# A change to a kernel

A Trainium2 kernel in Tile for eight cores. Each change is traced through the code before it is run; then its result is given, and at the end why.

## The inputs

From the reference program:

~~~python
D_MODEL = 2048
BATCH = 1
SEQ = 256
DEPTH = 2
HEAD_DIM = 128
GRID_W = 64
Q_BLOCK = 128
ROPE_THETA = 10000.0
EPS = 1e-6
A_HEADS = 4
A_KV_HEADS = 2
B_HEADS = 4
B_NOPE = 128
B_ROPE = 64
B_V = HEAD_DIM
B_Q_RANK = 384
B_KV_RANK = 256
C_HEADS = 4
C_KV_HEADS = 2
WINDOW = 128
D_HEADS = 4
D_HALF = HEAD_DIM // 2
N_BUCKETS = 32
MAX_DISTANCE = 128
N_BIAS_HEADS = C_HEADS + D_HEADS
D_FF = 4 * D_MODEL
N_MOD = 6
SPLIT_SIZES = (A_HEADS * HEAD_DIM, A_KV_HEADS * HEAD_DIM, A_KV_HEADS * HEAD_DIM,
               B_Q_RANK, B_KV_RANK, B_ROPE,
               C_HEADS * HEAD_DIM, C_KV_HEADS * HEAD_DIM, C_KV_HEADS * HEAD_DIM,
               D_HEADS * HEAD_DIM, D_HEADS * HEAD_DIM, D_HEADS * HEAD_DIM)
IN_COLS = sum(SPLIT_SIZES)
SPLIT_POINTS = tuple(int(v) for v in np.cumsum(SPLIT_SIZES)[:-1])
MIX_WIDTH = (A_HEADS + B_HEADS + C_HEADS + D_HEADS) * HEAD_DIM
kernel_name = 'hybrid_parallel_head_group_encoder'
_drawn_inputs = setup_float32
def setup_float32(seed: int = 0) -> dict:
    key = jax.random.key(0)
    ks = jax.random.split(key, 21)
    def nrm(k, shape, scale):
        return jax.random.normal(k, shape, jnp.float32) * scale
    def gain(k, shape):
        return 1.0 + 0.02 * jax.random.normal(k, shape, jnp.float32)
    return {
        'x': nrm(ks[0], (BATCH, SEQ, D_MODEL), 1.0),
        'c': nrm(ks[1], (BATCH, D_MODEL), 1.0),
        'w_ada': nrm(ks[2], (DEPTH, D_MODEL, N_MOD * D_MODEL), 0.5 * D_MODEL ** -0.5),
        'b_ada': nrm(ks[3], (DEPTH, N_MOD * D_MODEL), 0.02),
        'norm1': gain(ks[4], (DEPTH, D_MODEL)),
        'w_in': nrm(ks[5], (DEPTH, D_MODEL, IN_COLS), D_MODEL ** -0.5),
        'a_q_norm': gain(ks[6], (DEPTH, HEAD_DIM)),
        'a_k_norm': gain(ks[7], (DEPTH, HEAD_DIM)),
        'b_q_norm': gain(ks[8], (DEPTH, B_Q_RANK)),
        'b_kv_norm': gain(ks[9], (DEPTH, B_KV_RANK)),
        'b_w_uq': nrm(ks[10], (DEPTH, B_Q_RANK, B_HEADS * (B_NOPE + B_ROPE)), B_Q_RANK ** -0.5),
        'b_w_ukv': nrm(ks[11], (DEPTH, B_KV_RANK, B_HEADS * (B_NOPE + B_V)), B_KV_RANK ** -0.5),
        'c_sink': nrm(ks[12], (DEPTH, C_HEADS), 1.0),
        'd_lambda': nrm(ks[13], (DEPTH, 4, D_HALF), 0.1),
        'd_sub_norm': gain(ks[14], (DEPTH, HEAD_DIM)),
        'w_out': nrm(ks[15], (DEPTH, MIX_WIDTH, D_MODEL), MIX_WIDTH ** -0.5),
        'norm2': gain(ks[16], (DEPTH, D_MODEL)),
        'w_ff1': nrm(ks[17], (DEPTH, D_MODEL, D_FF), D_MODEL ** -0.5),
        'w_ff2': nrm(ks[18], (DEPTH, D_FF, D_MODEL), D_FF ** -0.5),
        'rel_bias': nrm(ks[19], (N_BUCKETS, N_BIAS_HEADS), 0.5),
        'final_norm': gain(ks[20], (D_MODEL,)),
    }
def setup_float32(seed=0):
    import zlib
    import numpy as np
    out = dict(_drawn_inputs(seed))
    spreads = {}
    factors = {'norm1': 8.0,
     'a_q_norm': 8.0,
     'a_k_norm': 8.0,
     'b_q_norm': 8.0,
     'b_kv_norm': 8.0,
     'b_w_uq': 2.945,
     'c_sink': 8.0,
     'd_lambda': 8.0,
     'd_sub_norm': 8.0,
     'norm2': 4.598,
     'final_norm': 2.866}
    for name, (base, spread) in spreads.items():
        noise = np.random.default_rng([zlib.crc32(name.encode()), seed]).standard_normal(out[name].shape)
        drawn = base * np.exp(spread * noise) if base else spread * noise
        out[name] = __import__('jax').numpy.asarray(drawn.astype(out[name].dtype))
    for name, factor in factors.items():
        out[name] = (out[name] * factor).astype(out[name].dtype)
    return out
def setup_inputs():
    return {k: jnp.asarray(v).astype(jnp.bfloat16) for k, v in setup_float32(0).items()}
~~~

## The kernel

This version passes the check below. Parts that the changes do not touch are left out, as marked.

~~~python
import math
import contextlib
import ml_dtypes
import numpy as np
import concourse.bass as bass
import concourse.tile as tile
from concourse import mybir
F32 = mybir.dt.float32
BF = mybir.dt.bfloat16
FH = mybir.dt.float16
AF = mybir.ActivationFunctionType
ALU = mybir.AluOpType
AX = mybir.AxisListType
ET = mybir.EngineType
MUL, ADD, SUB, MAX = ALU.mult, ALU.add, ALU.subtract, ALU.max
GROUPS = [list(range(8))]
RANK = ("core_a", "core_b", "hbm")
EPS = 1e-6
RING = 9
DEPTH = 3
NEG = -1.0e30
def input_shard_spec():
    return {
        "x": (None, None, RANK),
        "w_out": (None, None, RANK),
        "w_ff1": (None, None, RANK),
        "w_ff2": (None, RANK, None),
    }
def _bucket(rel):
    starts = [0, 1, 2, 3, 4, 5, 6, 7, 8, 12, 16, 23, 32, 46, 64, 91]
    n = abs(rel)
    b = max(i for i, s in enumerate(starts) if n >= s)
    return b + (16 if rel > 0 else 0)
# ... lines 34 to 43 left out
    def ang(pos):
        a = pos.astype(np.float32)[:, None] * inv[None, :]
        return np.concatenate([a, a], 1).T
    axial = np.concatenate([ang(tok // 64), ang(tok % 64)], 0)
    seq = np.concatenate([ang(tok), ang(tok)], 0)
    rope = np.stack([np.stack([np.cos(a), np.sin(a)], 1) for a in (axial, seq)]).astype(np.float32)
# ... lines 50 to 55 left out
    return oh.astype(b16), mask.astype(b16), rope, rot, np.eye(128, dtype=np.float32)
def kernel(tc, ins, outs):
    nc = tc.nc
    V, S, T, G, SP = nc.vector, nc.scalar, nc.tensor, nc.gpsimd, nc.sync
    out = outs[0]
    oh_np, mask_np, rope_np, rot_np, eye_np = _consts()
    oh_d = nc.inline_tensor(oh_np, name="onehot")
    mask_d = nc.inline_tensor(mask_np, name="maskrow")
    rope_d = nc.inline_tensor(rope_np, name="ropetab")
    rot_d = nc.inline_tensor(rot_np, name="rotmat")
    eye_d = nc.inline_tensor(eye_np, name="eyemat")
    scratch = nc.dram_tensor("bias_scratch", [2, 128, 512], BF)
    idx = {
        ET.PE: T.snap(T.partition_id() >> 1),
        ET.DVE: V.snap(V.partition_id() >> 1),
        ET.Activation: S.snap(S.partition_id() >> 1),
    }
    sp_pid = SP.snap(SP.partition_id())
    sp_type = SP.snap(sp_pid >> 1)
    sp_sub = SP.snap(sp_pid & 1)
    gp_pid = G.snap(G.partition_id())
    es = contextlib.ExitStack()
    with es:
        const = es.enter_context(tc.sbuf_pool(name="const", bufs=1))
# ... lines 80 to 84 left out
        tmp = es.enter_context(tc.sbuf_pool(name="tmp", bufs=3))
# ... lines 86 to 88 left out
        sp_ = es.enter_context(tc.psum_pool(name="spp", bufs=2))
        pp = es.enter_context(tc.psum_pool(name="pp", bufs=1))
        S.preload_act_table_set("natural_log_exp_and_others")
        identf = const.tile([128, 128], F32, name="identf")
        S.dma_start(out=identf[:], in_=eye_d[:, :])
        xin = const.tile([128, 2, 256], BF, name="xin")
        S.dma_start(out=xin[:], in_=ins["x"][0].rearrange("(t p) f -> p t f", p=128))
        PB = const.tile([32, 128], BF, name="PB")
        S.dma_start(out=PB[0:16, :], in_=ins["c"][0].rearrange("(k p) -> k p", p=128))
        S.dma_start(out=PB[16:18, :], in_=ins["a_q_norm"][:, :])
        S.dma_start(out=PB[18:20, :], in_=ins["a_k_norm"][:, :])
        S.dma_start(out=PB[20:26, :], in_=ins["b_q_norm"].rearrange("l (k p) -> (l k) p", p=128))
        S.dma_start(out=PB[26:30, :], in_=ins["b_kv_norm"].rearrange("l (k p) -> (l k) p", p=128))
        S.dma_start(out=PB[30:32, :], in_=ins["d_sub_norm"][:, :])
        PA = const.tile([32, 256], BF, name="PA")
        G.dma_start(out=PA[0:12, :], in_=ins["b_ada"].rearrange("l (m f) -> (l m) f", m=6)[:, bass.ds(gp_pid * 256, 256)])
        G.dma_start(out=PA[12:14, :], in_=ins["norm1"][:, bass.ds(gp_pid * 256, 256)])
        G.dma_start(out=PA[14:16, :], in_=ins["norm2"][:, bass.ds(gp_pid * 256, 256)])
        G.dma_start(out=PA[16:17, :], in_=ins["final_norm"].rearrange("(o f) -> o f", o=1)[:, bass.ds(gp_pid * 256, 256)])
        rb = const.tile([33, 2], BF, name="rb")
        G.dma_start(out=rb[0:32, :], in_=ins["rel_bias"][:, bass.ds((gp_pid & 3) * 2, 2)])
        G.dma_start(out=rb[32:33, :], in_=mask_d[:, bass.ds((gp_pid & 3) * 2, 2)])
        ohb = const.tile([33, 512], BF, name="ohb")
        G.dma_start(out=ohb[:], in_=oh_d[:, :])
        rotf = const.tile([128, 128], F32, name="rotf")
        G.dma_start(out=rotf[:], in_=rot_d[:, :])
        rope = const.tile([128, 2, 256], F32, name="rope")
        G.dma_start(out=rope[:], in_=rope_d[bass.ds((gp_pid >> 1) & 1, 1), :, :, :].rearrange("o p c t -> (o p) c t"))
        dl = const.tile([128, 2, 4, 64], BF, name="dl")
        G.dma_start(out=dl[:].rearrange("p a b c -> p (a b c)"), in_=ins["d_lambda"].rearrange("l a b -> (l a b)").partition_broadcast(128))
        csk = const.tile([128, 2, 2], BF, name="csk")
        for l in range(2):
            G.dma_start(out=csk[:, l, :], in_=ins["c_sink"][l, bass.ds((gp_pid & 1) * 2, 2)].partition_broadcast(128))
        hist = []
        def wdma(dst, src):
            i = SP.dma_start(out=dst, in_=src)
            if len(hist) >= DEPTH:
                tc.add_manual_dep(i.ins, hist[-DEPTH].ins.name, mybir.DependencyInfo(mybir.DependencyClass.Sync, mybir.DependencyReason.DATA), reason="pace")
            hist.append(i)
            return i
# ... lines 129 to 135 left out
        def load_ada(l, m):
            t = ring.tile([128, 16, 256], BF, name="wslot")
            src = ins["w_ada"][l].rearrange("(k p) n -> p k n", p=128)
            for h in range(2):
                wdma(t[:, h * 8:h * 8 + 8, :], src[:, h * 8:h * 8 + 8, bass.ds(sp_pid * 256 + m * 2048, 256)])
            adaT[l][m] = t
        def load_win(l):
            t = win_pool.tile([128, 16, 768], BF, name="win")
            uq = win_pool.tile([128, 3, 384], BF, name="uq")
            ukv = win_pool.tile([128, 2, 512], BF, name="ukv")
            wiT[l], uqT[l], ukvT[l] = t, uq, ukv
            src = ins["w_in"][l].rearrange("(k p) n -> p k n", p=128)
            def ld(dst, so, n):
                sl = bass.ds(so, n) if not isinstance(so, int) else slice(so, so + n)
                for h in range(2):
                    SP.dma_start(out=t[:, h * 8:h * 8 + 8, dst:dst + n], in_=src[:, h * 8:h * 8 + 8, sl])
            for arm in tc.Switch({ET.SP: sp_type}, 4):
                if arm == 0 or arm == 2:
                    b0 = 0 if arm == 0 else 1728
                    ld(256, b0 + 512 + sp_sub * 128, 128)
                    ld(0, b0 + sp_sub * 256, 256)
                    ld(384, b0 + 768 + sp_sub * 128, 128)
                elif arm == 1:
                    ld(384, 1408, 256)
                    ld(640, 1664, 64)
                    ld(704, 1664, 64)
                    SP.dma_start(out=ukv[:], in_=ins["b_w_ukv"][l].rearrange("(k p) n -> p k n", p=128)[:, :, bass.ds(sp_sub * 512, 512)])
                    ld(0, 1024, 384)
                    us = ins["b_w_uq"][l].rearrange("(k p) n -> p k n", p=128)
                    for hd in range(2):
                        SP.dma_start(out=uq[:, :, hd * 128:hd * 128 + 128], in_=us[:, :, bass.ds(sp_sub * 384 + hd * 192, 128)])
                        SP.dma_start(out=uq[:, :, 256 + hd * 64:320 + hd * 64], in_=us[:, :, bass.ds(sp_sub * 384 + hd * 192 + 128, 64)])
                else:
                    for c in (1, 0, 2):
                        ld(256 * c, 2752 + 512 * c + sp_sub * 256, 256)
        def load_wout(l):
            t = ring.tile([128, 16, 256], BF, name="wslot")
            src = ins["w_out"][l].rearrange("(k p) n -> p k n", p=128)
            for h in range(2):
                wdma(t[:, h * 8:h * 8 + 8, :], src[:, h * 8:h * 8 + 8, :])
            woT[l] = t
        def load_ff1(l):
            src = ins["w_ff1"][l].rearrange("(k p) n -> p k n", p=128)
            for c in range(4):
                t = ring.tile([128, 16, 256], BF, name="wslot")
                for h in range(2):
                    wdma(t[:, h * 8:h * 8 + 8, :], src[:, h * 8:h * 8 + 8, c * 256:c * 256 + 256])
                f1T[l][c] = t
        def load_ff2(l):
            src = ins["w_ff2"][l].rearrange("(k p) n -> p k n", p=128)
            for c in range(4):
                t = ring.tile([128, 8, 512], BF, name="wslot")
                for h in range(2):
                    wdma(t[:, h * 4:h * 4 + 4, :], src[:, h * 4:h * 4 + 4, c * 512:c * 512 + 512])
                f2T[l][c] = t
# ... lines 191 to 193 left out
        ident = const.tile([128, 128], BF, name="ident")
        V.tensor_copy(ident[:], identf[:])
        identh = const.tile([128, 128], FH, name="identh")
        V.tensor_copy(identh[:], identf[:])
        onesf = const.tile([128, 128], F32, name="onesf")
        V.memset(onesf[:], 1.0)
        epsc = const.tile([128, 1], F32, name="epsc")
        V.memset(epsc[:], EPS)
        def tok_sumsq(xt):
            sq = tmp.tile([128, 2, 128], F32, name="sq")
            S.activation(sq[:], xt[:], AF.Square)
            ps = pp.tile([128, 1], F32, name="mp")
            for j in range(2):
                T.matmul(ps[:], lhsT=sq[:, j, :], rhs=onesf[:, 0:1], start=(j == 0), stop=(j == 1))
            return ps
        def put_pair(dst, ps):
            V.tensor_copy(dst[:, 0:1], ps[:])
            V.tensor_tensor(dst[:, 1:2], ps[:], dst[:, 0:1], SUB)
        def logms(src, dst):
            V.tensor_reduce(dst, src, axis=AX.XY, op=ADD)
            S.activation(dst, dst, AF.Ln, bias=epsc[:], scale=1.0 / 2048)
        def row_of(col, name, pool):
            dg = tmp.tile([128, 128], F32, name="diag")
            V.tensor_scalar(dg[:], identf[:], col, None, MUL)
            ps = sp_.tile([128, 128], F32, name="sp")
            T.matmul(ps[:], lhsT=onesf[:], rhs=dg[:], start=True, stop=True)
            o = pool.tile([128, 128], F32, name=name)
            V.tensor_copy(o[:], ps[:])
            return o
        xs = []
        st_pay = const.tile([128, 4], BF, name="st_pay")
        for t in range(2):
            xt = xp.tile([128, 2, 128], F32, name=f"x{t}")
            pt_ = sp_.tile([128, 2, 128], BF, name="sp")
# ... lines 228 to 232 left out
        st_all = const.tile([128, 8, 4], BF, name="st_all")
# ... lines 234 to 236 left out
        pbT_ps = pp.tile([128, 32], BF, name="mp")
        T.transpose(pbT_ps[:], PB[:], ident[0:32, 0:32])
        pbc = const.tile([128, 32], F32, name="pbc")
        V.tensor_copy(pbc[:], pbT_ps[:])
        e = sm.tile([128, 16], F32, name="silu_e")
# ... lines 242 to 244 left out
        cs = const.tile([128, 16, 2], BF, name="cs")
# ... lines 246 to 248 left out
        pac = const.tile([128, 2, 17], F32, name="pac")
        for j in range(2):
            pa_ps = pp.tile([128, 17], BF, name="mp")
            T.transpose(pa_ps[:], PA[0:17, j * 128:j * 128 + 128], ident[0:17, 0:17])
            V.tensor_copy(pac[:, j, :], pa_ps[:])
        lm0 = const.tile([128, 2], F32, name="lm0")
        rs0 = []
        for t in range(2):
            logms(st_all[:, :, 2 * t:2 * t + 2], lm0[:, t:t + 1])
            r0 = sm.tile([128, 1], F32, name="r0")
            S.activation(r0[:], lm0[:, t:t + 1], AF.Exp, scale=-0.5)
            rs0.append(row_of(r0[:], f"rs0_{t}", const))
        def ada(l, m):
            ps = pp.tile([128, 2, 2], F32, name="mp")
            w = adaT[l][m]
            for j in range(2):
                for k in range(16):
                    T.matmul(ps[:, j, :], lhsT=w[:, k, j * 128:j * 128 + 128], rhs=cs[:, k, :], start=(k == 0), stop=(k == 15))
            o = const.tile([128, 2], F32, name=f"mod{l}_{m}")
            V.tensor_reduce(o[:], ps[:], axis=AX.X, op=ADD)
            V.tensor_tensor(o[:], o[:], pac[:, :, l * 6 + m], ADD)
            return o
        def gain(l, m, ncol):
            s = ada(l, m)
            g = const.tile([128, 2], F32, name=f"gain{l}_{m}")
            V.scalar_tensor_tensor(g[:], s[:], 1.0, pac[:, :, ncol], ADD, MUL)
            return g
        def send(cc, i, dst, src, **pat):
            inc = cc.remote_dma_broadcast_einops(dst[:], src[:], remote_sem=cc.sems[i], **pat)
            cc.wait_inc(cc.sems[i], inc, acquire=[dst[:]])
        AG = dict(repeat="R p f -> S p R f")
        A2A = dict(rearrange="R p S f -> S p R f")
        def gbuf(t):
            return ex.tile([128, 8, 260], FH, name=f"g{t}")
        def norm_payload(t, xt, g, shift):
            w = 129 if t == 0 else 128
            pay = ex.tile([128, 260], FH, name=f"pay{t}")
            ps = tok_sumsq(xt)
            for j in range(2):
                V.scalar_tensor_tensor(pay[:, j * w:j * w + 128], xt[:, j, :], g[:, j:j + 1], rs0[t][:], MUL, MUL)
                if t == 0:
                    V.tensor_copy(pay[:, j * w + 128:j * w + 129], shift[:, j:j + 1])
            put_pair(pay[:, 258:260].bitcast(BF), ps)
            if t == 1:
                V.memset(pay[:, 256:258], 0.0)
            return pay
        def ratio(t, gt):
            c = sm.tile([128, 1], F32, name="lr")
            logms(gt[:, :, 258:260].bitcast(BF), c[:])
            V.tensor_tensor(c[:], c[:], lm0[:, t:t + 1], SUB)
            S.activation(c[:], c[:], AF.Exp, scale=-0.5)
            return c
        def zmm(ps, gt, t, lhs, exact=False):
            w = 129 if (t == 0 and not exact) else 128
            for k in range(16):
                o = (k % 2) * w
                T.matmul(ps[:, 0:w], lhsT=lhs(k), rhs=gt[:, k // 2, o:o + w], start=(k == 0), stop=(k == 15))
        class Proj:
            def __init__(self, l, gts):
                self.l, self.gts, self.rows, self.bias = l, gts, {}, {}
            def __call__(self, t, c, out_, scale=1.0, eng="act"):
                w = wiT[self.l]
                ps = zp.tile([128, 512], F32, name="z")
# ... lines 312 to 320 left out
                if t == 0:
                    b = sm.tile([128, 1], F32, name=f"zb{c}")
                    V.tensor_scalar(b[:], ps[:, 128:129], scale, None, MUL)
                    self.bias[c] = b
                z = tmp.tile([128, 128], F32, name="zt")
# ... lines 326 to 328 left out
                else:
                    V.tensor_scalar(out_, z[:], scale, self.bias[c][:], MUL, ADD)
        held = {}
        def hold():
            held.clear()
            for i in (0, 1, 2):
                held[i] = act.tile([128, 256], F32, name=f"f{i}")
            for i in (9, 10, 11, 12):
                held[i] = act.tile([128, 128], F32, name=f"f{i}")
            held["v"] = act.tile([128, 2, 2, 128], FH, name="vtok")
            held["c"] = act.tile([128, 8], F32, name="cols")
        def fa(i, w=256):
            return held[i] if i in held else act.tile([128, w], F32, name=f"f{i}")
        def hc(i):
            return held["c"][:, i:i + 1]
        def tr_tok(src, dst):
            ps = sp_.tile([128, 128], FH, name="sp")
            T.transpose(ps[:], src, identh[:])
            V.tensor_copy(dst, ps[:])
        def squares(srcs):
            sqs = []
            for s in srcs:
                q = tmp.tile([128, 128], F32, name="sqa")
                S.activation(q[:], s, AF.Square)
                sqs.append(q)
            return sqs
        def norm_row(srcs, n):
            ps = sp_.tile([128, 128], F32, name="sp")
            sqs = squares(srcs)
            for i, q in enumerate(sqs):
                T.matmul(ps[:], lhsT=onesf[:], rhs=q[:], start=(i == 0), stop=(i == len(sqs) - 1))
            rn = tmp.tile([128, 128], F32, name="rn")
            S.activation(rn[:], ps[:], AF.Ln, bias=epsc[:], scale=1.0 / n)
            S.activation(rn[:], rn[:], AF.Exp, scale=-0.5)
            return rn
        def norm_col(srcs, n, post, c):
            ps = pp.tile([128, 1], F32, name="mp")
            sqs = squares(srcs)
            for i, q in enumerate(sqs):
                T.matmul(ps[:], lhsT=q[:], rhs=onesf[:, 0:1], start=(i == 0), stop=(i == len(sqs) - 1))
            S.activation(c, ps[:], AF.Ln, bias=epsc[:], scale=1.0 / n)
            S.activation(c, c, AF.Exp, scale=-0.5)
            V.tensor_scalar(c, c, post, None, MUL)
            return c
        def rope_mix(src, t, cos, rmat):
            sl = slice(t * 128, t * 128 + 128)
            ps = sp_.tile([128, 128], F32, name="sp")
            T.matmul(ps[:], lhsT=rmat, rhs=src, start=True, stop=True)
            a = tmp.tile([128, 128], F32, name="ra")
            b = tmp.tile([128, 128], F32, name="rb_")
            V.tensor_tensor(a[:], src, cos[:, sl], MUL)
            V.tensor_tensor(b[:], ps[:], rope[:, 1, sl], MUL)
            return a, b
        def softmax(src, n, scale, sink=None):
            mx = sm.tile([128, n], F32, name=f"mx{n}")
# ... lines 384 to 387 left out
            nm = sm.tile([128, n], F32, name=f"nm{n}")
            V.tensor_scalar(nm[:], mx[:], scale, -1.0, MUL, MUL)
            p = tmp.tile([128, n, 256], FH, name=f"p{n}")
            su = sm.tile([128, n], F32, name=f"su{n}")
            for i in range(n):
                S.activation(p[:, i, :], src[i], AF.Exp, bias=nm[:, i:i + 1], scale=scale, accum_out=su[:, i:i + 1])
            if sink is not None:
                e_ = sm.tile([128, 1], F32, name="es")
# ... lines 396 to 399 left out
        def pv(p, n, diags, v):
            ps = lp.tile([128, 512], F32, name="lg")
            for kb in range(2):
                for i in range(n):
                    T.matmul(ps[:, kb * 128:kb * 128 + 128], lhsT=p[:, i, kb * 128:kb * 128 + 128], rhs=diags[i][:], start=(i == 0), stop=(i == n - 1))
            pt = tmp.tile([128, 256], FH, name="pt")
            V.tensor_copy(pt[:], ps[:, 0:256])
            o = pp.tile([128, 256], F32, name="op")
            for kb in range(2):
                T.matmul(o[:, 0:128], lhsT=v(kb), rhs=pt[:, kb * 128:kb * 128 + 128], start=(kb == 0), stop=(kb == 1))
            return o
        def diag(col):
            d = tmp.tile([128, 128], FH, name="dg")
            V.tensor_scalar(d[:], identh[:], col, None, MUL)
            return d
        class Arm:
            def __init__(self, l, gts, po):
                self.l, self.po = l, po
                self.proj = Proj(l, gts)
                self.setup()
                for t in range(2):
                    self.project(t)
            def put(self, qb, j, o):
                S.copy(self.po[qb][:, j * 128:j * 128 + 128], o[:, 0:128])
        class ArmA(Arm):
            def setup(self):
                l = self.l
                self.gc, self.gr = [], []
                for i, col in enumerate((16 + l, 18 + l)):
                    gc = fa(i)
                    V.tensor_scalar(gc[:], rope[:, 0, :], pbc[:, col:col + 1], None, MUL)
                    gr = act.tile([128, 128], F32, name=f"gr{i}")
                    V.tensor_scalar(gr[:], rotf[:], pbc[:, col:col + 1], None, MUL)
                    self.gc.append(gc)
                    self.gr.append(gr)
                self.k = fa(2)
                self.v = held["v"]
                self.q, self.qs = {}, {}
            def project(self, t):
# ... lines 439 to 445 left out
                vt = tmp.tile([128, 128], FH, name="vt")
# ... lines 447 to 456 left out
            def attend(self, qb):
                for j in range(2):
                    lg = lp.tile([128, 512], F32, name="lg")
                    T.matmul(lg[:, 0:256], lhsT=self.q[qb, j][:], rhs=self.k[:], start=True, stop=True)
                    p, su = softmax([lg[:, 0:256]], 1, self.qs[qb, j])
                    self.put(qb, j, pv(p, 1, [diag(su[:])], lambda kb: self.v[:, kb, 0, :]))
        class ArmC(Arm):
            def setup(self):
                self.k = fa(2)
                self.v = held["v"]
                self.q = {}
            def project(self, t):
                self.proj(t, 2, self.k[:, t * 128:t * 128 + 128])
                vt = tmp.tile([128, 128], FH, name="vt")
                self.proj(t, 3, vt[:], eng="dve")
                tr_tok(vt[:], self.v[:, t, 0, :])
                for j in range(2):
                    q = fa(9 + 2 * t + j, 128)
                    self.proj(t, j, q[:], scale=128 ** -0.5)
                    self.q[t, j] = q
            def attend(self, qb):
                for j in range(2):
                    lg = lp.tile([128, 512], F32, name="lg")
                    T.matmul(lg[:, 0:256], lhsT=ident[:], rhs=bias[j][:, qb, :], start=True, stop=False)
                    T.matmul(lg[:, 0:256], lhsT=self.q[qb, j][:], rhs=self.k[:], start=False, stop=True)
                    p, su = softmax([lg[:, 0:256]], 1, 1.0, sink=sinkf[:, self.l, j:j + 1])
                    self.put(qb, j, pv(p, 1, [diag(su[:])], lambda kb: self.v[:, kb, 0, :]))
        class ArmD(Arm):
            def setup(self):
                l = self.l
                self.nlam, self.sg = hc(4), hc(5)
                V.tensor_scalar(self.nlam, lam[:, l:l + 1], -1.0, None, MUL)
                V.tensor_scalar(self.sg, pbc[:, 30 + l:31 + l], 1.0 - lam_init[l], None, MUL)
                self.k = [fa(0), fa(1)]
                self.v = held["v"]
                self.q = {}
            def project(self, t):
                for j in range(2):
                    self.proj(t, 2 + j, self.k[j][:, t * 128:t * 128 + 128], eng="act" if j else "dve")
                for j in range(2):
                    q = fa(9 + 2 * t + j, 128)
                    self.proj(t, j, q[:], scale=0.125)
                    self.q[t, j] = q
                for j in range(2):
                    vt = tmp.tile([128, 128], FH, name="vt")
                    self.proj(t, 4 + j, vt[:], eng="dve")
                    tr_tok(vt[:], self.v[:, t, j, :])
            def attend(self, qb):
                for j in range(2):
                    lgs = [lp.tile([128, 512], F32, name="lg") for i in range(2)]
                    c = slice(0, 256)
                    for i, lg in enumerate(lgs):
                        h = slice(i * 64, i * 64 + 64)
                        T.matmul(lg[:, c], lhsT=ident[:], rhs=bias[j][:, qb, :], start=True, stop=False)
                        T.matmul(lg[:, c], lhsT=self.q[qb, j][h, :], rhs=self.k[j][h, :], start=False, stop=True)
                    p, su = softmax([lg[:, c] for lg in lgs], 2, 1.0)
                    V.tensor_tensor(su[:, 1:2], su[:, 1:2], self.nlam, MUL)
                    o = pv(p, 2, [diag(su[:, 0:1]), diag(su[:, 1:2])], lambda kb: self.v[:, kb, j, :])
                    rn = norm_row([o[:, 0:128]], 128)
                    V.scalar_tensor_tensor(self.po[qb][:, j * 128:j * 128 + 128], o[:, 0:128], self.sg, rn[:], MUL, MUL)
        class ArmB(Arm):
            def setup(self):
                self.kr = fa(2)
                self.kn = [fa(0), fa(1)]
                self.v = held["v"]
                self.qn, self.qs = {}, {}
            def project(self, t):
                l = self.l
                sl = slice(t * 128, t * 128 + 128)
                uq, ukv = uqT[l], ukvT[l]
                lf = {c: act.tile([128, 128], F32, name=f"lf{c}") for c in range(6)}
                lat = {c: act.tile([128, 128], FH, name=f"lat{c}") for c in range(5)}
                for c in (3, 4, 5):
                    self.proj(t, c, lf[c][:])
                rn = norm_row([lf[3][:], lf[4][:]], 256)
                for c in (3, 4):
                    V.scalar_tensor_tensor(lat[c][:], lf[c][:], pbc[:, 23 + 2 * l + c:24 + 2 * l + c], rn[:], MUL, MUL)
                a, b = rope_mix(lf[5][:], t, rope[:, 0, :], rotf[:])
                V.tensor_tensor(self.kr[:, sl], a[:], b[:], ADD)
                self.proj(t, 0, lf[0][:])
                ps = sp_.tile([128, 256], F32, name="sp")
                for j in range(2):
# ... lines 539 to 543 left out
                ps = sp_.tile([128, 256], F32, name="sp")
# ... lines 545 to 548 left out
                for c in range(3):
                    V.tensor_scalar(lat[c][:], lf[c][:], pbc[:, 20 + 3 * l + c:21 + 3 * l + c], None, MUL)
                self.qs[t] = norm_col([lf[0][:], lf[1][:], lf[2][:]], 384, 192 ** -0.5, hc(t))
                qr = act.tile([128, 128], F32, name="qr")
                for j in (2, 0, 1):
                    ps = sp_.tile([128, 128], F32, name="sp")
                    for k in range(3):
                        T.matmul(ps[:], lhsT=uq[:, k, j * 128:j * 128 + 128], rhs=lat[k][:], start=(k == 0), stop=(k == 2))
                    if j == 2:
                        V.tensor_copy(qr[:], ps[:])
                        a, b = rope_mix(qr[:], t, rope[:, 0, :], rotf[:])
                        V.tensor_tensor(qz[t][0][0:64, :], a[0:64, :], b[0:64, :], ADD)
                        V.tensor_tensor(qz[t][1][64:128, :], a[64:128, :], b[64:128, :], ADD)
                    else:
                        self.qn[t, j] = fa(9 + 2 * t + j, 128)
                        S.copy(self.qn[t, j][:], ps[:])
            def attend(self, qb):
                for j in range(2):
                    lg = lp.tile([128, 512], F32, name="lg")
                    T.matmul(lg[:, 0:256], lhsT=self.qn[qb, j][:], rhs=self.kn[j][:], start=True, stop=False)
                    T.matmul(lg[:, 0:256], lhsT=qz[qb][j][:], rhs=self.kr[:], start=False, stop=True)
                    p, su = softmax([lg[:, 0:256]], 1, self.qs[qb])
                    self.put(qb, j, pv(p, 1, [diag(su[:])], lambda kb: self.v[:, kb, j, :]))
# ... lines 572 to 574 left out
        with tc.collective(replica_groups=GROUPS, shared_outs=[g[:] for g in gts], sems=2) as cc:
            for t in range(2):
                pay = ex.tile([128, 260], FH, name=f"pay{t}")
                for j in range(2):
                    h = tmp.tile([128, 128], F32, name="zt")
# ... lines 580 to 583 left out
        bias = [const.tile([128, 2, 256], BF, name=f"bias{h}") for h in range(2)]
        rbb = const.tile([33, 2, 128], BF, name="rbb")
        V.tensor_copy(rbb[:], rb[:].unsqueeze(2).to_broadcast([33, 2, 128]))
        for h in range(2):
            bp = lp.tile([128, 512], F32, name="lg")
            T.matmul(bp[:], lhsT=rbb[:, h, :], rhs=ohb[:], start=True, stop=True)
            bs = tmp.tile([128, 512], BF, name="big")
# ... lines 591 to 596 left out
        lam = const.tile([128, 2], F32, name="lam")
        lam_init = [0.8 - 0.6 * math.exp(-0.3 * l) for l in range(2)]
        for l in range(2):
            pr = sm.tile([128, 2, 64], F32, name="lamp")
            V.tensor_tensor(pr[:, 0, :], dl[:, l, 0, :], dl[:, l, 1, :], MUL)
            V.tensor_tensor(pr[:, 1, :], dl[:, l, 2, :], dl[:, l, 3, :], MUL)
            ls = sm.tile([128, 2], F32, name="lams")
# ... lines 604 to 607 left out
        sinkf = const.tile([128, 2, 2], F32, name="sinkf")
        V.tensor_copy(sinkf[:], csk[:])
        qz = [[const.tile([128, 128], F32, name=f"qz{t}{j}") for j in range(2)] for t in range(2)]
        for t in range(2):
            for j in range(2):
                V.memset(qz[t][j][:], 0.0)
        for l in range(2):
# ... lines 615 to 625 left out
            po = [act.tile([128, 256], FH, name=f"po{t}") for t in range(2)]
            state = {}
            hold()
            tc.switch_hint(idx, 4, label=f"P{l}")
            for arm in tc.Switch(idx, 4, hint=f"P{l}"):
                state[arm] = (ArmA, ArmB, ArmC, ArmD)[arm](l, gts, po)
                state[arm].attend(0)
            ots = [ex.tile([128, 8, 256], FH, name=f"o{t}") for t in range(2)]
            g2s = [gbuf(t) for t in range(2)]
            with tc.collective(replica_groups=GROUPS, shared_outs=[b[:] for b in ots + g2s], sems=4) as cc:
                send(cc, 0, ots[0], po[0], **AG)
                tc.switch_hint(idx, 4, label=f"Q{l}")
                for arm in tc.Switch(idx, 4, hint=f"Q{l}"):
                    state[arm].attend(1)
# ... lines 640 to 644 left out
                for t in range(2):
                    ps = zp.tile([128, 512], F32, name="z")
                    x2 = xp.tile([128, 2, 128], F32, name=f"x{t}")
# ... lines 648 to 653 left out
            us = [act.tile([128, 8, 128], FH, name=f"u{t}") for t in range(2)]
            ub = act.tile([128, 8], F32, name="ub")
            for t in range(2):
                rr = row_of(ratio(t, g2s[t])[:], f"rr{t}", act)
                for c in range(8):
                    ps = zp.tile([128, 512], F32, name="z")
# ... lines 660 to 662 left out
                    z = tmp.tile([128, 128], F32, name="zt")
                    V.tensor_tensor(z[:], ps[:, 0:128], rr[:], MUL)
                    r = tmp.tile([128, 128], F32, name="relu")
# ... lines 666 to 672 left out
            ys = [ex.tile([128, 8, 256], FH, name=f"y{t}") for t in range(2)]
            rcs = [ex.tile([128, 8, 256], FH, name=f"o{t}") for t in range(2)]
            gts = [gbuf(t) for t in range(2)]
            xn = [None, None]
            def ff2(t, q):
                ps = zp.tile([128, 512], F32, name="z")
                for i in range(4):
                    c = q * 4 + i
                    for k in range(8):
                        T.matmul(ps[:, i * 128:i * 128 + 128], lhsT=f2T[l][q][:, k, i * 128:i * 128 + 128], rhs=us[t][:, k, :], start=(k == 0), stop=(k == 7))
                dst = ys[t][:, 2 * q:2 * q + 2, :].rearrange("p a b -> p (a b)")
                if q % 2:
                    S.copy(dst, ps[:])
                else:
                    V.tensor_copy(dst, ps[:])
            def fold(t):
                x2 = xp.tile([128, 2, 128], F32, name=f"x{t}")
                ps = pp.tile([128, 256], F32, name="op")
# ... lines 691 to 697 left out
                pay = ex.tile([128, 260], FH, name=f"pay{t}")
                ss = tok_sumsq(x2)
                ps = sp_.tile([128, 2, 128], FH, name="sp")
                for j in range(2):
                    xg = tmp.tile([128, 128], FH, name="xg")
# ... lines 703 to 720 left out
        for t in range(2):
            c = ratio(t, gts[t])
            for h in range(2):
                ob = act.tile([128, 4, 256], BF, name=f"of{h}")
# ... lines 725 to 731 left out
~~~

## The check

Each version is built for the chip and then run in the instruction-level simulator with its race detector on. The run must end, and the outputs must be finite and agree with the reference within bounds. A version can fail by a data race, a semaphore race, a deadlock, NaN or inf, wrong values, a read of memory that it has not written, or a refusal by the build. The simulator fills memory that was never written with NaN and refuses most reads of bytes that still belong to an earlier tile. Tile gives a tile its slot at its first write; tiles of one tag take their slots in the order in which the code first writes them, while other ready work may be reordered; a deadlock over slots is found when the kernel is built.

## Change 1, to the kernel above

~~~diff
--- before.py
+++ after.py
@@ -8,6 +8,7 @@
 F32 = mybir.dt.float32
 BF = mybir.dt.bfloat16
 FH = mybir.dt.float16
+FR = mybir.dt.float32r
 AF = mybir.ActivationFunctionType
 ALU = mybir.AluOpType
 AX = mybir.AxisListType
@@ -89,10 +90,11 @@
         sp_ = es.enter_context(tc.psum_pool(name="spp", bufs=2))
         pp = es.enter_context(tc.psum_pool(name="pp", bufs=1))
         S.preload_act_table_set("natural_log_exp_and_others")
+        ac_pid = S.snap(S.partition_id())
+        xin = const.tile([128, 2, 256], BF, name="xin")
+        S.dma_start(out=xin[:], in_=ins["x"][0].rearrange("(t p) f -> p t f", p=128))
         identf = const.tile([128, 128], F32, name="identf")
         S.dma_start(out=identf[:], in_=eye_d[:, :])
-        xin = const.tile([128, 2, 256], BF, name="xin")
-        S.dma_start(out=xin[:], in_=ins["x"][0].rearrange("(t p) f -> p t f", p=128))
         PB = const.tile([32, 128], BF, name="PB")
         S.dma_start(out=PB[0:16, :], in_=ins["c"][0].rearrange("(k p) -> k p", p=128))
         S.dma_start(out=PB[16:18, :], in_=ins["a_q_norm"][:, :])
@@ -101,24 +103,25 @@
         S.dma_start(out=PB[26:30, :], in_=ins["b_kv_norm"].rearrange("l (k p) -> (l k) p", p=128))
         S.dma_start(out=PB[30:32, :], in_=ins["d_sub_norm"][:, :])
         PA = const.tile([32, 256], BF, name="PA")
-        G.dma_start(out=PA[0:12, :], in_=ins["b_ada"].rearrange("l (m f) -> (l m) f", m=6)[:, bass.ds(gp_pid * 256, 256)])
-        G.dma_start(out=PA[12:14, :], in_=ins["norm1"][:, bass.ds(gp_pid * 256, 256)])
-        G.dma_start(out=PA[14:16, :], in_=ins["norm2"][:, bass.ds(gp_pid * 256, 256)])
-        G.dma_start(out=PA[16:17, :], in_=ins["final_norm"].rearrange("(o f) -> o f", o=1)[:, bass.ds(gp_pid * 256, 256)])
+        S.dma_start(out=PA[0:12, :], in_=ins["b_ada"].rearrange("l (m f) -> (l m) f", m=6)[:, bass.ds(ac_pid * 256, 256)])
+        S.dma_start(out=PA[12:14, :], in_=ins["norm1"][:, bass.ds(ac_pid * 256, 256)])
+        S.dma_start(out=PA[14:16, :], in_=ins["norm2"][:, bass.ds(ac_pid * 256, 256)])
+        S.dma_start(out=PA[16:17, :], in_=ins["final_norm"].rearrange("(o f) -> o f", o=1)[:, bass.ds(ac_pid * 256, 256)])
+        rotf = const.tile([128, 128], F32, name="rotf")
+        rope = const.tile([128, 2, 256], F32, name="rope")
+        dl = const.tile([128, 2, 4, 64], BF, name="dl")
+        csk = const.tile([128, 2, 2], BF, name="csk")
         rb = const.tile([33, 2], BF, name="rb")
-        G.dma_start(out=rb[0:32, :], in_=ins["rel_bias"][:, bass.ds((gp_pid & 3) * 2, 2)])
-        G.dma_start(out=rb[32:33, :], in_=mask_d[:, bass.ds((gp_pid & 3) * 2, 2)])
         ohb = const.tile([33, 512], BF, name="ohb")
-        G.dma_start(out=ohb[:], in_=oh_d[:, :])
-        rotf = const.tile([128, 128], F32, name="rotf")
-        G.dma_start(out=rotf[:], in_=rot_d[:, :])
-        rope = const.tile([128, 2, 256], F32, name="rope")
-        G.dma_start(out=rope[:], in_=rope_d[bass.ds((gp_pid >> 1) & 1, 1), :, :, :].rearrange("o p c t -> (o p) c t"))
-        dl = const.tile([128, 2, 4, 64], BF, name="dl")
-        G.dma_start(out=dl[:].rearrange("p a b c -> p (a b c)"), in_=ins["d_lambda"].rearrange("l a b -> (l a b)").partition_broadcast(128))
-        csk = const.tile([128, 2, 2], BF, name="csk")
-        for l in range(2):
-            G.dma_start(out=csk[:, l, :], in_=ins["c_sink"][l, bass.ds((gp_pid & 1) * 2, 2)].partition_broadcast(128))
+        def late_loads():
+            G.dma_start(out=rotf[:], in_=rot_d[:, :])
+            G.dma_start(out=rope[:], in_=rope_d[bass.ds((gp_pid >> 1) & 1, 1), :, :, :].rearrange("o p c t -> (o p) c t"))
+            G.dma_start(out=rb[0:32, :], in_=ins["rel_bias"][:, bass.ds((gp_pid & 3) * 2, 2)])
+            G.dma_start(out=rb[32:33, :], in_=mask_d[:, bass.ds((gp_pid & 3) * 2, 2)])
+            G.dma_start(out=ohb[:], in_=oh_d[:, :])
+            G.dma_start(out=dl[:].rearrange("p a b c -> p (a b c)"), in_=ins["d_lambda"].rearrange("l a b -> (l a b)").partition_broadcast(128))
+            for l in range(2):
+                G.dma_start(out=csk[:, l, :], in_=ins["c_sink"][l, bass.ds((gp_pid & 1) * 2, 2)].partition_broadcast(128))
         hist = []
         def wdma(dst, src):
             i = SP.dma_start(out=dst, in_=src)
@@ -145,11 +148,18 @@
             ukv = win_pool.tile([128, 2, 512], BF, name="ukv")
             wiT[l], uqT[l], ukvT[l] = t, uq, ukv
             src = ins["w_in"][l].rearrange("(k p) n -> p k n", p=128)
+            local = []
+            def ldma(dst, src):
+                i = SP.dma_start(out=dst, in_=src)
+                if len(local) >= DEPTH:
+                    tc.add_manual_dep(i.ins, local[-DEPTH].ins.name, mybir.DependencyInfo(mybir.DependencyClass.Sync, mybir.DependencyReason.DATA), reason="pace")
+                local.append(i)
             def ld(dst, so, n):
                 sl = bass.ds(so, n) if not isinstance(so, int) else slice(so, so + n)
                 for h in range(2):
-                    SP.dma_start(out=t[:, h * 8:h * 8 + 8, dst:dst + n], in_=src[:, h * 8:h * 8 + 8, sl])
+                    ldma(t[:, h * 8:h * 8 + 8, dst:dst + n], src[:, h * 8:h * 8 + 8, sl])
             for arm in tc.Switch({ET.SP: sp_type}, 4):
+                local.clear()
                 if arm == 0 or arm == 2:
                     b0 = 0 if arm == 0 else 1728
                     ld(256, b0 + 512 + sp_sub * 128, 128)
@@ -159,12 +169,12 @@
                     ld(384, 1408, 256)
                     ld(640, 1664, 64)
                     ld(704, 1664, 64)
-                    SP.dma_start(out=ukv[:], in_=ins["b_w_ukv"][l].rearrange("(k p) n -> p k n", p=128)[:, :, bass.ds(sp_sub * 512, 512)])
+                    ldma(ukv[:], ins["b_w_ukv"][l].rearrange("(k p) n -> p k n", p=128)[:, :, bass.ds(sp_sub * 512, 512)])
                     ld(0, 1024, 384)
                     us = ins["b_w_uq"][l].rearrange("(k p) n -> p k n", p=128)
                     for hd in range(2):
-                        SP.dma_start(out=uq[:, :, hd * 128:hd * 128 + 128], in_=us[:, :, bass.ds(sp_sub * 384 + hd * 192, 128)])
-                        SP.dma_start(out=uq[:, :, 256 + hd * 64:320 + hd * 64], in_=us[:, :, bass.ds(sp_sub * 384 + hd * 192 + 128, 64)])
+                        ldma(uq[:, :, hd * 128:hd * 128 + 128], us[:, :, bass.ds(sp_sub * 384 + hd * 192, 128)])
+                        ldma(uq[:, :, 256 + hd * 64:320 + hd * 64], us[:, :, bass.ds(sp_sub * 384 + hd * 192 + 128, 64)])
                 else:
                     for c in (1, 0, 2):
                         ld(256 * c, 2752 + 512 * c + sp_sub * 256, 256)
@@ -195,25 +205,25 @@
         V.tensor_copy(ident[:], identf[:])
         identh = const.tile([128, 128], FH, name="identh")
         V.tensor_copy(identh[:], identf[:])
-        onesf = const.tile([128, 128], F32, name="onesf")
+        onesf = const.tile([128, 128], FR, name="onesf")
         V.memset(onesf[:], 1.0)
         epsc = const.tile([128, 1], F32, name="epsc")
         V.memset(epsc[:], EPS)
         def tok_sumsq(xt):
-            sq = tmp.tile([128, 2, 128], F32, name="sq")
+            sq = tmp.tile([128, 2, 128], FR, name="sq")
             S.activation(sq[:], xt[:], AF.Square)
-            ps = pp.tile([128, 1], F32, name="mp")
+            ps = pp.tile([128, 2], F32, name="mp")
             for j in range(2):
-                T.matmul(ps[:], lhsT=sq[:, j, :], rhs=onesf[:, 0:1], start=(j == 0), stop=(j == 1))
+                T.matmul(ps[:], lhsT=sq[:, j, :], rhs=onesf[:, 0:2], start=(j == 0), stop=(j == 1))
             return ps
         def put_pair(dst, ps):
-            V.tensor_copy(dst[:, 0:1], ps[:])
-            V.tensor_tensor(dst[:, 1:2], ps[:], dst[:, 0:1], SUB)
+            V.tensor_copy(dst[:, 0:1], ps[:, 0:1])
+            V.tensor_tensor(dst[:, 1:2], ps[:, 0:1], dst[:, 0:1], SUB)
         def logms(src, dst):
             V.tensor_reduce(dst, src, axis=AX.XY, op=ADD)
             S.activation(dst, dst, AF.Ln, bias=epsc[:], scale=1.0 / 2048)
         def row_of(col, name, pool):
-            dg = tmp.tile([128, 128], F32, name="diag")
+            dg = tmp.tile([128, 128], FR, name="diag")
             V.tensor_scalar(dg[:], identf[:], col, None, MUL)
             ps = sp_.tile([128, 128], F32, name="sp")
             T.matmul(ps[:], lhsT=onesf[:], rhs=dg[:], start=True, stop=True)
@@ -234,6 +244,9 @@
         with tc.collective(replica_groups=GROUPS, shared_outs=[st_all[:]], sems=1) as cc:
             inc = cc.remote_dma_broadcast_einops(st_all[:], st_pay[:], remote_sem=cc.sems[0], repeat="R p f -> S p R f")
             cc.wait_inc(cc.sems[0], inc, acquire=[st_all[:]])
+        late_loads()
+        rotr = const.tile([128, 128], FR, name="rotr")
+        V.tensor_copy(rotr[:], rotf[:])
         pbT_ps = pp.tile([128, 32], BF, name="mp")
         T.transpose(pbT_ps[:], PB[:], ident[0:32, 0:32])
         pbc = const.tile([128, 32], F32, name="pbc")
@@ -332,13 +345,13 @@
         def hold():
             held.clear()
             for i in (0, 1, 2):
-                held[i] = act.tile([128, 256], F32, name=f"f{i}")
+                held[i] = act.tile([128, 256], FR, name=f"f{i}")
             for i in (9, 10, 11, 12):
-                held[i] = act.tile([128, 128], F32, name=f"f{i}")
+                held[i] = act.tile([128, 128], FR, name=f"f{i}")
             held["v"] = act.tile([128, 2, 2, 128], FH, name="vtok")
             held["c"] = act.tile([128, 8], F32, name="cols")
         def fa(i, w=256):
-            return held[i] if i in held else act.tile([128, w], F32, name=f"f{i}")
+            return held[i] if i in held else act.tile([128, w], FR, name=f"f{i}")
         def hc(i):
             return held["c"][:, i:i + 1]
         def tr_tok(src, dst):
@@ -348,7 +361,7 @@
         def squares(srcs):
             sqs = []
             for s in srcs:
-                q = tmp.tile([128, 128], F32, name="sqa")
+                q = tmp.tile([128, 128], FR, name="sqa")
                 S.activation(q[:], s, AF.Square)
                 sqs.append(q)
             return sqs
@@ -362,11 +375,11 @@
             S.activation(rn[:], rn[:], AF.Exp, scale=-0.5)
             return rn
         def norm_col(srcs, n, post, c):
-            ps = pp.tile([128, 1], F32, name="mp")
+            ps = pp.tile([128, 2], F32, name="mp")
             sqs = squares(srcs)
             for i, q in enumerate(sqs):
-                T.matmul(ps[:], lhsT=q[:], rhs=onesf[:, 0:1], start=(i == 0), stop=(i == len(sqs) - 1))
-            S.activation(c, ps[:], AF.Ln, bias=epsc[:], scale=1.0 / n)
+                T.matmul(ps[:], lhsT=q[:], rhs=onesf[:, 0:2], start=(i == 0), stop=(i == len(sqs) - 1))
+            S.activation(c, ps[:, 0:1], AF.Ln, bias=epsc[:], scale=1.0 / n)
             S.activation(c, c, AF.Exp, scale=-0.5)
             V.tensor_scalar(c, c, post, None, MUL)
             return c
@@ -428,7 +441,7 @@
                 for i, col in enumerate((16 + l, 18 + l)):
                     gc = fa(i)
                     V.tensor_scalar(gc[:], rope[:, 0, :], pbc[:, col:col + 1], None, MUL)
-                    gr = act.tile([128, 128], F32, name=f"gr{i}")
+                    gr = act.tile([128, 128], FR, name=f"gr{i}")
                     V.tensor_scalar(gr[:], rotf[:], pbc[:, col:col + 1], None, MUL)
                     self.gc.append(gc)
                     self.gr.append(gr)
@@ -524,14 +537,14 @@
                 l = self.l
                 sl = slice(t * 128, t * 128 + 128)
                 uq, ukv = uqT[l], ukvT[l]
-                lf = {c: act.tile([128, 128], F32, name=f"lf{c}") for c in range(6)}
+                lf = {c: act.tile([128, 128], FR, name=f"lf{c}") for c in range(6)}
                 lat = {c: act.tile([128, 128], FH, name=f"lat{c}") for c in range(5)}
                 for c in (3, 4, 5):
                     self.proj(t, c, lf[c][:])
                 rn = norm_row([lf[3][:], lf[4][:]], 256)
                 for c in (3, 4):
                     V.scalar_tensor_tensor(lat[c][:], lf[c][:], pbc[:, 23 + 2 * l + c:24 + 2 * l + c], rn[:], MUL, MUL)
-                a, b = rope_mix(lf[5][:], t, rope[:, 0, :], rotf[:])
+                a, b = rope_mix(lf[5][:], t, rope[:, 0, :], rotr[:])
                 V.tensor_tensor(self.kr[:, sl], a[:], b[:], ADD)
                 self.proj(t, 0, lf[0][:])
                 ps = sp_.tile([128, 256], F32, name="sp")
@@ -549,14 +562,14 @@
                 for c in range(3):
                     V.tensor_scalar(lat[c][:], lf[c][:], pbc[:, 20 + 3 * l + c:21 + 3 * l + c], None, MUL)
                 self.qs[t] = norm_col([lf[0][:], lf[1][:], lf[2][:]], 384, 192 ** -0.5, hc(t))
-                qr = act.tile([128, 128], F32, name="qr")
+                qr = act.tile([128, 128], FR, name="qr")
                 for j in (2, 0, 1):
                     ps = sp_.tile([128, 128], F32, name="sp")
                     for k in range(3):
                         T.matmul(ps[:], lhsT=uq[:, k, j * 128:j * 128 + 128], rhs=lat[k][:], start=(k == 0), stop=(k == 2))
                     if j == 2:
                         V.tensor_copy(qr[:], ps[:])
-                        a, b = rope_mix(qr[:], t, rope[:, 0, :], rotf[:])
+                        a, b = rope_mix(qr[:], t, rope[:, 0, :], rotr[:])
                         V.tensor_tensor(qz[t][0][0:64, :], a[0:64, :], b[0:64, :], ADD)
                         V.tensor_tensor(qz[t][1][64:128, :], a[64:128, :], b[64:128, :], ADD)
                     else:
@@ -607,7 +620,7 @@
             V.tensor_scalar(lam[:, l:l + 1], lam[:, l:l + 1], lam_init[l], None, ADD)
         sinkf = const.tile([128, 2, 2], F32, name="sinkf")
         V.tensor_copy(sinkf[:], csk[:])
-        qz = [[const.tile([128, 128], F32, name=f"qz{t}{j}") for j in range(2)] for t in range(2)]
+        qz = [[const.tile([128, 128], FR, name=f"qz{t}{j}") for j in range(2)] for t in range(2)]
         for t in range(2):
             for j in range(2):
                 V.memset(qz[t][j][:], 0.0)
@@ -629,14 +642,12 @@
             tc.switch_hint(idx, 4, label=f"P{l}")
             for arm in tc.Switch(idx, 4, hint=f"P{l}"):
                 state[arm] = (ArmA, ArmB, ArmC, ArmD)[arm](l, gts, po)
-                state[arm].attend(0)
+                for qb in range(2):
+                    state[arm].attend(qb)
             ots = [ex.tile([128, 8, 256], FH, name=f"o{t}") for t in range(2)]
             g2s = [gbuf(t) for t in range(2)]
             with tc.collective(replica_groups=GROUPS, shared_outs=[b[:] for b in ots + g2s], sems=4) as cc:
                 send(cc, 0, ots[0], po[0], **AG)
-                tc.switch_hint(idx, 4, label=f"Q{l}")
-                for arm in tc.Switch(idx, 4, hint=f"Q{l}"):
-                    state[arm].attend(1)
                 send(cc, 1, ots[1], po[1], **AG)
                 gate1 = ada(l, 2)
                 g2 = gain(l, 4, 14 + l)
~~~

### Trace

1. Hunks in diff order.
 - `FR = mybir.dt.float32r` is a new dtype name.
 - `ac_pid` is snapped on the Activation queue, the `xin` load goes before `identf`, and four `PA` loads move from GpSimd to Activation.
 - `late_loads()` gathers the loads of `rotf`, `rope`, `rb`, `ohb`, `dl` and `csk`.
 - `ldma` paces the loads inside the SP Switch through `local`.
 - `onesf`, `sq`, `diag`, `sqa`, `f*`, `gr*`, `lf*`, `qr` and `qz*` become FR.
 - The PSUM tile `mp` grows from `[128, 1]` to `[128, 2]` in `tok_sumsq` and `norm_col`.
 - `late_loads()` is called after the statistics collective, and `rotr` is added.
 - `attend(1)` moves into the P Switch; the Q Switch and its hint go.

2. Activation-queue loads. Does the offset belong to the right engine? `ac_pid = S.snap(S.partition_id())` is snapped on S, and only `S.dma_start` uses it, as in `bass.ds(ac_pid * 256, 256)`. Core 0 reads columns 0..255, core 3 reads 768..1023 and core 7 reads 1792..2047 of 2048: in bounds. Neither side casts (BF to BF), so the hardware descriptor path is legal: the Trainium skill's DMA page ties only casts and accumulates to GpSimd. `PA` rows 0..16 are all written by the four loads, and the transpose reads `PA[0:17, ...]`. Every byte read is covered.

3. `late_loads` and first readers. Who writes `rotf`, `rope`, `rb`, `ohb`, `dl`, `csk` before they are read? The tiles are created early but written only by `late_loads()`, called after the first collective.
 - `V.tensor_copy(rotr[:], rotf[:])` follows directly, after the DMA in program order.
 - `rbb` (from `rb`), the bias matmul (`ohb`), the `lam` code (`dl`), `sinkf` (`csk`) and the arms (`rope`) come later still.
 - Left-out lines 228–236 lie between, but they concern `pt_`, `st_pay` and `st_all`.

 `rb` rows 0..31 and 32 are both loaded, and both `csk` layers are loaded by the loop. The loads read constants and inputs only, so they wait on nothing that could wait on them. Each DMA-to-reader edge is a tracked tile access.

4. `ldma` pacing. Could a wait refer to a DMA in another arm, or to a later one? `local.clear()` runs at the head of each arm.
 - Arm 0: three `ld` calls give six DMAs. Index 0 has length 0, so no dep; index 3 depends on `local[-3]`, index 0; index 5 depends on index 2.
 - Arm 1: 6 + 1 + 2 + 4 = 13 DMAs; the seventh, `ukv` at index 6, waits on index 3; the last, index 12, waits on index 9.
 - Arm 3: six, like arm 0.

 Every target precedes its waiter on the same SP queue and in the same arm, so there is no cycle. The calls have the form of `wdma`, and the list is created anew for each `load_win(l)`. Destination slices are unchanged: arm 1 still fills `uq` 0..383 and `t` 0..767. Closed by `local.clear()`.

5. FR matmuls: do both operands match everywhere printed?
 - `tok_sumsq`: `sq` FR with `onesf[:, 0:2]` FR, out `[128, 2]`.
 - `row_of`: `onesf` and `dg`, both FR.
 - `norm_row`, `norm_col`: `q` FR with `onesf` FR.
 - ArmA, ArmC, ArmD `attend`: `self.q` is fa(9..12), `self.k` is fa(0..2), all FR. In ArmA the q assignment is in left-out lines, but its k is `fa(2)`.
 - ArmB `attend`: `qn`, `kn` from `fa`; `qz`, `kr` FR.
 - `rope_mix` in ArmB: `rotr` with `lf[5]` or `qr`, both FR.
 - ArmA: `gr` is FR; its `src` is built in left-out lines 439–456 and cannot be checked.

 Bias matmuls stay BF by BF, and `T.transpose(ps[:], src, identh[:])` stays FH. No printed pair mixes F32 with FR.

6. Who writes FR bytes? A DMA of F32 into FR would be a cast, which the skill allows on GpSimd only; the diff loads `rotf` as F32 and converts with `V.tensor_copy`. Other FR tiles come from VectorE or ScalarE outputs. `V.memset(onesf[:], 1.0)` and `V.memset(qz[t][j][:], 0.0)` write FR directly. Is memset legal for that dtype? The Trainium skill does not say; the element is 4 bytes and both values are exact. It stays a residual build risk, with no printed line against it.

7. Wider `mp`. `[128, 2]` F32 is 8 bytes in a bank of 2 KiB, so no new bank is taken. Both columns are written: j=0 with start, j=1 with stop; in ArmB's `norm_col` i=0..2. Readers take `ps[:, 0:1]` in `put_pair` and in the Ln activation. `put_pair` reads one PSUM input beside an SBUF one, which VectorE permits. `fold` holds `ss` and its use is partly left out; the printed helper handles the new shape.

8. ArmD with 64 rows. `self.q[qb, j][h, :]` and `self.k[j][h, :]` start both at 0 or both at 64, a legal row-tile position, and the output is 128 partitions. The BF bias matmul with start precedes into the same columns of the same bank; MATMULs complete in program order on TensorE, and two separate `lg` tiles hold i=0 and i=1. One row-tile question: the full-row bias matmul for i=1 and the 64-row one for i=0 go to different live tiles, hence different banks. This matches the prior addressing.

9. The moved `attend(1)`. Which waits left with the Q Switch? It waited on `q`, `k`, `v`, `qs`, all written by `project(t)` for both t in `__init__`, before the loop `for qb in range(2)`. `bias`, `sinkf` and the zero fill of `qz` precede the layer loop, and ArmB's `project(t)` writes the halves of `qz`. `po[1]` is now first written in the P Switch and read by `send(cc, 1, ots[1], po[1], **AG)` afterwards. Each arm fills both halves j=0 and j=1 of `po[qb]`. `self.qs[qb]` for ArmB are columns `hc(0)`, `hc(1)`; ArmD uses 4 and 5, so nothing overlaps. `lg`, `op`, `p1`/`p2`, `pt` and `dg` rotate as in sequential calls: the second call's allocation waits on readers already issued. The hint label `Q{l}` disappears together with its Switch, leaving no unmatched hint.

10. Space. FR and F32 are both 4 bytes, so no tile grows; `rotr` adds 512 bytes per partition. The full total cannot be formed from the printed pools.

11. Numerics. Gains of 8 on `a_q_norm` and `a_k_norm` give logits of spread near 64, so operand rounding in q and k matters. Payloads `pay` are already FH (11 significant bits), and inputs are BF. The Trainium skill gives no mantissa width for float32r; a width at or above that of FH adds an error of the size already carried. The `NEG` mask travels in BF, and the λ path is in F32, both unaffected. `row_of` rounds one scale per token, a relative error common to the row.

12. Weighing. No printed race, cycle or unwritten read appears. Riskiest new access: FR operands in matmuls, closed on printed lines by every partner being FR and by `onesf[:, 0:2]`. Residuals, in order: a build refusal on FR memset or on an unseen F32 partner in ArmA, then added rounding in the sharp softmax. The forecast is a pass.

Verdict before the run: it passes the check (chance of passing: 73 in 100).

### Result

The version was refused by the build.

~~~text
AssertionError: memset: ap has dtype dt.float32r, which MEMSET cannot write (the compiler back end fails NEFF generation with NCC_IXCG864, an ISA check); memset a float32 bitcast of the access pattern instead, ap.bitcast(dt.float32), which fills it with the constant's float32 bits (a float32r matmul truncates the low 12 mantissa bits of whatever the tile holds)
~~~

## Trying a fix

Step 6 of the trace named this risk, a build refusal of a memset on FR. The message confirms it: MEMSET cannot write `dt.float32r`. Both `V.memset(onesf[:], 1.0)` and `V.memset(qz[t][j][:], 0.0)` have such an output since the change made `onesf` and `qz` FR. A repair must fill both through a `F32` bitcast, as the message proposes.

~~~diff
--- before.py
+++ after.py
@@ -207,5 +207,5 @@
         V.tensor_copy(identh[:], identf[:])
         onesf = const.tile([128, 128], FR, name="onesf")
-        V.memset(onesf[:], 1.0)
+        V.memset(onesf[:].bitcast(F32), 1.0)
         epsc = const.tile([128, 1], F32, name="epsc")
         V.memset(epsc[:], EPS)
@@ -624,5 +624,5 @@
         for t in range(2):
             for j in range(2):
-                V.memset(qz[t][j][:], 0.0)
+                V.memset(qz[t][j][:].bitcast(F32), 0.0)
         for l in range(2):
             load_wout(l)
~~~

The two bitcasts give MEMSET a 4-byte dtype that it can write, and 1.0 and 0.0 lose nothing when 12 low mantissa bits are cut. Tiles, sizes and order stay as they were. The refusal may have hidden a second fault: an F32 partner of an FR operand in left-out lines, or the truncation of q and k ahead of a softmax with gains of 8. These leave a real risk, yet a pass is likelier. Chance of passing: 66 in 100.

The patched version passed the check.

The run confirms that filling `onesf` and the four `qz` tiles through the bitcast cures the fault, and that no second fault stops the check; the patched version was not run on a chip. Nothing of the change is given up. The cause's "must fill both through a `F32` bitcast" is too strong: `V.tensor_copy` from an F32 tile also fills an FR one, as for `rotr`. Neither hunk was tested alone.

## Why change 1 failed

The rule comes from the build: a memset may not write through an access pattern typed float32r, whatever the element's width or the constant's value. Of the five fills that the change retypes, the one of `onesf` comes first in the code and likely raised the refusal. Before the change the same two memset lines wrote tiles typed `F32`, which protected them.

On a chip. The build refuses this version, so no program exists and nothing reaches a chip.

The trace in hindsight. Step 6 found the right lines and asked the right question, then left it as "a residual build risk, with no printed line against it". Its support, that the element is 4 bytes and both values are exact, does not answer whether an instruction accepts a dtype. Step 12 listed "a build refusal on FR memset" first among its residuals and still forecast a pass.

There was printed evidence for caution. The diff retypes tiles under five unchanged memsets, and the Trainium skill's DMA page treats float32r as a type of its own: a float32r source is read as float32, and a float32r destination always casts. Step 6 used that cast rule for DMA and did not carry the doubt over to memset.

Its other residuals, an unseen F32 partner in ArmA and the rounding ahead of the sharp softmax, did not stop the patched version. The pacing in step 4 and the wider `mp` in step 7 hold.

To carry over. When a change retypes a tile to float32r for matmuls, list every instruction that writes it: a memset of that access pattern is refused by the build, and a memset can put the constant in through a float32 bitcast.
